# A change to a kernel

A Trainium2 kernel in Tile. Each change is traced through the code before it is run; then its result is given, and at the end why.

## The inputs

From the reference program:

~~~python
D_MODEL = 1024
BATCH = 1
SEQ = 256
DEPTH = 1
N_MEM = 256
D_FF = 2816
NORM_EPS = 1e-6
NEG_INF = -1e30
FORCE_SCORE = 1e4
NSA_HEADS = 8
NSA_GROUPS = 2
NSA_HPG = NSA_HEADS // NSA_GROUPS
NSA_HEAD_DIM = 64
CMP_BLOCK = 32
CMP_STRIDE = 16
CMP_HIDDEN = 256
SEL_BLOCK = 64
SEL_TOPK = 16
WINDOW = 512
WIN_QBLOCK = 128
SEL_QCHUNK = 16
REL_BUCKETS = 32
REL_MAX_DIST = 128
DN_HEADS = 4
DN_HEAD_DIM = 128
DN_CONV = 4
DN_CHUNK = 64
X_HEADS = 4
X_HEAD_DIM = 128
N_BRANCH = 3
NSA_Q = NSA_HEADS * NSA_HEAD_DIM
NSA_KV = NSA_GROUPS * NSA_HEAD_DIM
DN_W = DN_HEADS * DN_HEAD_DIM
X_W = X_HEADS * X_HEAD_DIM
IN_SPLITS = (NSA_Q, 6 * NSA_KV, 3 * NSA_HEADS, 3 * DN_W, DN_HEADS, DN_HEADS, DN_W, X_W)
IN_WIDTH = NSA_Q + 6 * NSA_KV + 3 * NSA_HEADS + 3 * DN_W + 2 * DN_HEADS + DN_W + X_W
DEPTH_2 = 2
D_CONV = D_MODEL // 2
D_POOL = D_MODEL // 2
CONV_K = 31
POOL_WINDOWS = (2, 4, 8, 16)
N_POOL_GROUPS = len(POOL_WINDOWS)
POOL_GROUP = D_POOL // N_POOL_GROUPS
N_BRANCHES = 2
def setup_inputs(seed=0):
    out = dict(first_inputs(seed))
    for name, value in second_inputs(seed + 1).items():
        if name != "x":
            out[name + "_2"] = value
    return out
def setup_inputs(seed=0):
    import zlib
    import numpy as np
    out = dict(_drawn_inputs(seed))
    spreads = {}
    factors = {'ffn1_pre_norm': 2.872,
     'ffn1_post_norm': 4.124,
     'cmp_pos_k': 8.0,
     'dn_out_norm': 3.703,
     'mem_norm': 8.0,
     'mix_post_norm': 4.019,
     'ffn2_pre_norm': 4.852,
     'ffn2_post_norm': 6.469,
     'mixer_norm_g_2': 5.493,
     'b_ada_2': 3.068,
     'conv_b_2': 8.0,
     'conv_ln_g_2': 8.0,
     'conv_ln_b_2': 8.0,
     'b_conv_out_2': 8.0,
     'pool_scale_2': 3.626,
     'ffn_norm_g_2': 3.329,
     'b_router_group_2': 8.0,
     'b_router_expert_2': 8.0}
    for name, (base, spread) in spreads.items():
        noise = np.random.default_rng([zlib.crc32(name.encode()), seed]).standard_normal(out[name].shape)
        drawn = base * np.exp(spread * noise) if base else spread * noise
        out[name] = jnp.asarray(drawn.astype(out[name].dtype))
    for name, factor in factors.items():
        out[name] = (out[name] * factor).astype(out[name].dtype)
    return out
~~~

## The kernel

This version passes the check below. Parts that the changes do not touch are left out, as marked.

~~~python
import ml_dtypes
import numpy as np
from collections import deque
from contextlib import ExitStack
import concourse.bass as bass
import concourse.bacc as bacc
import concourse.tile as tile
from concourse import mybir
from concourse.bass_utils import run_bass_kernel_spmd
F32 = mybir.dt.float32
F32R = mybir.dt.float32r
BF16 = mybir.dt.bfloat16
# ... lines 13 to 16 left out
T = 256
KD = 8
# ... lines 19 to 33 left out
class Packer:
    def __init__(self):
        self.parts = []
        self.off = {}
        self.width = 0
    def add(self, name, arr):
        arr = np.asarray(arr)
        arr = arr.reshape(arr.shape[0], -1)
        if arr.shape[0] < 128:
            arr = np.concatenate([arr, np.zeros((128 - arr.shape[0], arr.shape[1]), np.float32)], 0)
        self.off[name] = (self.width, arr.shape[1])
        self.parts.append(arr)
        self.width += arr.shape[1]
    def array(self):
        return np.ascontiguousarray(np.concatenate(self.parts, 1).astype(np.float32, copy=False))
# ... lines 49 to 66 left out
    same = (i[:, None] // 64) == (i[None, :] // 64)
# ... lines 68 to 92 left out
CAP = 32
MR = 7
W_IN_DN = 1304
def pack(inp):
    I = {n: np.asarray(v) for n, v in inp.items()}
    g = {n: Packer() for n in ("base", "mix", "mixt", "mixb", "l2", "l2b")}
    base, mix = g["base"], g["mix"]
# ... lines 100 to 170 left out
    for l in range(2):
# ... lines 172 to 180 left out
        d[f"ada{l}"] = np.ascontiguousarray(wa.reshape(24, 128, 2048))
# ... lines 182 to 195 left out
class Split:
    def __init__(self, body, raw, hw, eng):
        self.b, self.raw, self.hw, self.eng = body, raw, hw, eng
        self.parts = [None, None]
    def __getitem__(self, i):
        if self.parts[i] is None:
            b, hw = self.b, self.hw
            hi = b.wk.tile([128, 1024], F32R, name="hi", tag="hi", bufs=b.nhl)
            lo = b.wk.tile([128, 1024], F32R, name="lo", tag="lo", bufs=b.nhl)
            src = self.raw[:, i * hw:(i + 1) * hw]
            b.nc.scalar.copy(hi[:, 0:hw], src)
# ... lines 207 to 212 stand in the diff
        nc = tc.nc
        self.es = es
        self.cp = es.enter_context(tc.tile_pool(name="const", bufs=1))
        self.ring = es.enter_context(tc.tile_pool(name="ring", bufs=ring))
        self.seq = deque([self.ring] * ring)
        self.nhl = hl
        self.loeng = nc.vector
        self.keep = es.enter_context(tc.tile_pool(name="keep", bufs=1))
        self.dram = es.enter_context(tc.tile_pool(name="dram", bufs=1, space=bass.MemoryType.DRAM))
        self.tiles = {}
        self.load_consts("base", self.cp)
    def load_consts(self, grp, pool):
        w = sum(x[1] for x in self.off[grp].values())
        t = pool.tile([128, w], self.a["c_" + grp].dtype, name="c_" + grp, bufs=1)
# ... lines 227 to 233 stand in the diff
        self.nw = nw
    def C(self, name, i=None, n=1):
        t = self.tiles[name]
        return t if i is None else t[:, i:i + n]
    S = C
# ... lines 239 to 241 left out
        t = pool.tile([128, 2048], F32, name="raw", tag="raw")
        self.nc.sync.dma_start(t[:, 0:w], ap)
        return t
    def split(self, raw, w=2048, eng=None):
# ... lines 246 to 250 left out
        hi, lo = w[b // 8]
# ... lines 252 to 259 left out
        hi, lo = w
# ... lines 261 to 265 left out
        nc.tensor.matmul(out, lhsT=xh[:, k, tk], rhs=lo[:, c], start=False, stop=False)
        nc.tensor.matmul(out, lhsT=xl[:, k, tk], rhs=hi[:, c], start=False, stop=stop)
    def psw(self, shape, name="w", dt=F32):
        return self.ps.tile(shape, dt, name=name, tag="w", bufs=self.nw)
    def xsplit(self, src, hi, lo):
        nc = self.nc
        nc.scalar.copy(hi, src)
        nc.vector.tensor_tensor(lo, src, hi.bitcast(F32), ALU.subtract)
# ... lines 274 to 295 stand in the diff
            u = self.t1([128, T], "u")
# ... lines 297 to 309 stand in the diff
        self.tiles["half_" + name] = t
        return "half_" + name
    def accs(self):
        return [self.ps.tile([128, 2, T], F32, name=f"acc{i}", tag=f"acc{i}") for i in range(4)]
    def zeros(self, pool):
        zf = pool.tile([128, 1], F32, name="zf", bufs=1)
        self.nc.vector.memset(zf, 0.0)
        self.zr = pool.tile([128, 1], F32R, name="zr", bufs=1)
        self.nc.vector.tensor_copy(self.zr, zf)
    def zero_banks(self, acc):
# ... lines 320 to 343 stand in the diff
            w = self.wslot(a[name + "_gu"][j])
            g = self.psw([128, 2, T], name="gu")
# ... lines 346 to 358 stand in the diff
                if j % 8 == 7:
                    next(side, None)
            if pend is not None:
                down(*pend)
                pend = None
            if j % 2:
                pend = (j // 2, acts)
# ... lines 366 to 376 stand in the diff
    def mem_norm(self, es):
        nc, a = self.nc, self.a
        p = es.enter_context(self.tc.tile_pool(name="memx", bufs=1, reuse_waits="tile"))
        m = p.tile([128, KD, T], F32, name="memx")
        nc.scalar.dma_start(m, a["memT"])
        r = self.rsq(self.sumsq([m[:, k, :] for k in range(KD)], "mss"), 1024, "mr")
        mh = p.tile([128, KD, T], F32R, name="mh")
        ml = p.tile([128, KD, T], F32R, name="ml")
        for k in range(KD):
            u = self.t1([128, T], "u")
            nc.vector.scalar_tensor_tensor(u, m[:, k, :], self.C("mem_norm", k), r, ALU.mult, ALU.mult)
            self.xsplit(u, mh[:, k, :], ml[:, k, :])
        self.memn = (mh, ml)
    def mem_kv(self):
        nc, a = self.nc, self.a
        self.mK = self.b1.tile([128, 4, T], F32, name="mK")
        self.mV = self.b1.tile([128, 2, 512], F32, name="mV")
        for sl in range(2):
            w = self.wslot(a["memk"][sl])
            for i in range(2):
                ps = self.psw([128, T], name="mk")
                self.dense(w, i * KD, self.memn, ps)
                nc.scalar.copy(self.mK[:, sl * 2 + i, :], ps)
        ws = [self.wslot(a["memv"][sl]) for sl in range(2)]
        ps = [self.psw([128, 512], name="mv") for _ in range(2)]
        for k in range(KD):
            for tt in range(2):
                self.mm3t(ps[tt], ws[k // 4][(k % 4) // 2], (k, k % 2), 512, self.memn, tt, k == 0, k == KD - 1)
        for tt in range(2):
            nc.scalar.copy(self.mV[:, tt, :], ps[tt])
# ... lines 407 to 413 stand in the diff
        return self.wk.tile(shape, dt, name=name, tag="m4", bufs=6)
    def m2(self, shape, name, dt=F32):
        return self.wk.tile(shape, dt, name=name, tag="m2", bufs=4)
    def t4(self, shape, name, dt=F32):
        return self.wk.tile(shape, dt, name=name, tag="t4", bufs=self.n4)
    def t2(self, shape, name, dt=F32):
        return self.wk.tile(shape, dt, name=name, tag="t2", bufs=self.n2)
    def t1(self, shape, name, dt=F32):
        return self.wk.tile(shape, dt, name=name, tag="t1", bufs=self.n1)
# ... lines 423 to 438 stand in the diff
            return wk.tile(shape, F32, name=name, bufs=1)
        ws = [self.split(self.load(a["wtok"][s], 1152), 1152) for s in range(2)]
        V = small([128, 2, 256], "V")
        gab = small([128, 2, 32], "gab")
        ps = [self.psw([128, 288], name="tok") for _ in range(2)]
# ... lines 444 to 446 left out
        for tt in range(2):
            nc.vector.tensor_copy(gab[:, tt, :], ps[tt][:, 256:288])
            nc.scalar.copy(V[:, tt, :], ps[tt][:, 0:256])
        th = small([128, 2, 28], "th")
        nc.scalar.activation(th[:, :, 0:24], gab[:, :, 0:24], AF.Tanh, scale=0.5)
        nc.scalar.activation(th[:, :, 24:28], gab[:, :, 28:32], AF.Tanh, scale=0.5)
        sg = small([128, 2, 28], "sgate")
        nc.vector.tensor_scalar(sg, th, 0.5, 0.5, ALU.mult, ALU.add)
        beta = sg[:, :, 24:28]
        z = small([128, 2, 4], "z")
        nc.vector.tensor_tensor(z, gab[:, :, 24:28], C("dtb").unsqueeze(1).to_broadcast([128, 2, 4]), ALU.add)
# ... lines 458 to 501 left out
        ss = self.pc([8, T], "ss8")
        for h in range(8):
            sq = self.t1([128, T], "sq8")
# ... lines 505 to 507 left out
        nc.scalar.activation(r8, ss, AF.Sqrt, bias=C("eps4")[0:8, :], scale=1.0)
# ... lines 509 to 543 left out
        XT, X, MT = [None] * 2, [None] * 2, [None] * 2
# ... lines 545 to 558 left out
            nc.tensor.matmul(pgb, lhsT=C("ones"), rhs=Ald[tt], start=True, stop=True)
# ... lines 560 to 748 left out
        for c in range(4):
            po = self.pn([128, T], "po")
            for tt in range(2):
                nk = (tt + 1) * 128
                P2 = [self.m2([128, 2, 256], "P2") for _ in range(2 if tt else 1)]
                grp = [(b_, g) for b_ in range(2) for g in range(2)]
# ... lines 755 to 780 left out
                nc.vector.tensor_tensor(sm, sm, sg[:, tt, 8:24].rearrange("p (b a c) -> p b a c", b=2, a=2)[:, :, :, c], ALU.mult)
                for b_, g in grp:
# ... lines 783 to 786 left out
                for kt in range(nkt):
                    pT = self.pn([128, 2, 2, 128], "pT")
                    for b_, g in grp:
                        self.tr(pT[:, b_, g, :], Pg[b_][g][:, kt * 128:kt * 128 + 128])
                    t = self.m2([128, 2, 2, 128], "PT")
                    (nc.scalar.copy if kt else nc.vector.tensor_copy)(t, pT)
# ... lines 793 to 796 left out
                PcT = self.e1([15, 2, 128], "PcT")
                nc.scalar.copy(PcT[0:nb], pcT[0:nb])
# ... lines 799 to 806 left out
            self.xsplit(po, nh[:, c, :], nl[:, c, :])
        if dbg:
            dbg("oN", nh.bitcast(F32))
            dbg("oD", dnh.bitcast(F32))
# ... lines 811 to 817 stand in the diff
                nc.tensor.matmul(pl[:, tt, :], lhsT=qm[:, tt * 128:tt * 128 + 128], rhs=self.mK[:, h, :], start=True, stop=True)
            mx = self.wk.tile([128, 2], F32, name="mmx", tag="mmx", bufs=2)
            sm = self.wk.tile([128, 2], F32, name="msm", tag="msm", bufs=2)
            nc.vector.tensor_reduce(mx, pl, AX.X, ALU.max, negate=True)
            nc.vector.tensor_scalar(mx, mx, DN_SCALE, None, ALU.mult)
            P = self.m2([128, 2, 256], "Pm")
            for tt in range(2):
                nc.scalar.activation(P[:, tt, :], pl[:, tt, :], AF.Exp, bias=mx[:, tt:tt + 1], scale=DN_SCALE, accum_out=sm[:, tt:tt + 1])
# ... lines 826 to 837 left out
            self.xsplit(po, mh[:, h, :], ml[:, h, :])
        if dbg:
            dbg("oM", mh.bitcast(F32))
        z4 = self.t4([128, 4, T], "z4")
        pso = self.pc([4, T], "pso")
        for h in range(4):
            sq = self.t1([128, T], "sqo")
            nc.scalar.activation(sq, oT[:, h, :], AF.Square)
            nc.tensor.matmul(pso, lhsT=C("onecol")[:, 7 - h:11 - h], rhs=sq, start=h == 0, stop=h == 3)
        ro = self.t1([4, T], "ro")
        nc.scalar.activation(ro, pso, AF.Sqrt, bias=C("eps")[0:4, :], scale=1.0 / 128)
# ... lines 849 to 866 left out
        def gates(bi):
            G = [self.wk.tile([128, 4, T], F32, name="G", tag="G", bufs=4) for _ in range(2)]
            for c2 in range(4):
                w = self.wslot(a["wbg"][bi * 4 + c2])
                for i in range(2):
                    ps = self.psw([128, T], name="bg")
                    self.dense(w, i * KD, u, ps)
                    nc.scalar.activation(G[c2 // 2][:, (c2 % 2) * 2 + i, :], ps, AF.Tanh, scale=0.5)
            return G
        def branch(n, G, xs):
            for sl in range(2):
                wb = self.wslot(a["wb_" + n][sl])
                for i in range(4):
                    ps = self.psw([128, T], name="br")
# ... lines 881 to 883 left out
                    yield sl, i, t
        G0 = gates(0)
        G2 = gates(2)
        for _ in branch("nsa", G0, (nh, nl)):
# ... lines 888 to 895 left out
        mgh = [self.t4([128, 4, T], "mgh", F32R) for _ in range(2)]
        mgl = [self.t4([128, 4, T], "mgl", F32R) for _ in range(2)]
        for ci in range(KD):
            h_, l_ = mgh[ci // 4][:, ci % 4, :], mgl[ci // 4][:, ci % 4, :]
# ... lines 900 to 905 stand in the diff
            for i in range(2):
# ... lines 907 to 913 stand in the diff
        nc.scalar.activation(ca, C("c"), AF.Silu)
        mod = self.keep.tile([128, 48], F32, name=f"mod{l}")
        for r in range(3):
            acc = self.wk.tile([128, 2048], F32, name="adaacc", tag="adaacc", bufs=1)
            for k in range(KD):
                w = self.load(a[f"ada{l}"][r * KD + k])
                for h in range(2):
                    c = slice(h * 1024, h * 1024 + 1024)
                    if k == 0:
                        nc.vector.tensor_scalar(acc[:, c], w[:, c], ca[:, k:k + 1], None, ALU.mult)
                    else:
                        nc.vector.scalar_tensor_tensor(acc[:, c], w[:, c], ca[:, k:k + 1], acc[:, c], ALU.mult, ALU.add)
                if k < KD - 1:
                    yield
            ps = self.psw([128, 512], "ada")
            for b in range(4):
                nc.tensor.matmul(ps[b * 32:b * 32 + 32], lhsT=C("ones")[:, 0:32], rhs=acc[:, b * 512:b * 512 + 512], start=True, stop=True)
            row = self.wk.tile([128, 512], F32, name="row", tag="row", bufs=1)
            nc.scalar.copy(row, ps)
            pt = self.psw([128, 4, 128], "adat")
            for j in range(4):
                self.tr(pt[:, j, :], row[:, j * 128:j * 128 + 128])
            nc.vector.tensor_copy(mod[:, r * 16:r * 16 + 16].rearrange("p (b j) -> p j b", j=4), pt[:, :, 0:128:32])
            if r == 2:
                nc.vector.tensor_tensor(mod, mod, C(f"b_ada{l}"), ALU.add)
                A = self.keep.tile([128, 16], F32, name=f"modA{l}")
                nc.vector.scalar_tensor_tensor(A[:, 0:8], mod[:, 8:16], 1.0, C(f"mixer_norm_g{l}"), ALU.add, ALU.mult)
                nc.vector.scalar_tensor_tensor(A[:, 8:16], mod[:, 32:40], 1.0, C(f"ffn_norm_g{l}"), ALU.add, ALU.mult)
                self.tiles[f"mod{l}"], self.tiles[f"modA{l}"] = mod, A
            yield
    def extra_ring(self, es, n, name="ringx"):
        p = es.enter_context(self.tc.tile_pool(name=name, bufs=n, reuse_waits="tile"))
        self.seq.extend([p] * n)
        def drop():
# ... lines 948 to 975 stand in the diff
        slots = {}
        def chunk(ci, name, alloc=self.psw):
            if ci // 2 not in slots:
                slots[ci // 2] = self.split(self.pre.pop(ci // 2, None) or self.load(a[f"pin{l}"][ci // 2]))
# ... lines 980 to 984 left out
        acc = self.early.tile([128, 4, T], F32, name="cacc", tag="cacc", bufs=1)
        b2 = self.t1([128, 4], "b2")
        nc.vector.tensor_scalar(b2, C(f"conv_b{l}"), 2.0, None, ALU.mult)
        mu = self.ps.tile([128, T], F32, name="mu", tag="pl")
        def conv():
            for c in range(4):
                nc.vector.tensor_scalar(acc[:, c, :], vp[:, c, 0:T], C(f"conv_w{l}", c * 31), b2[:, c:c + 1], ALU.mult, ALU.add)
                for i in range(1, 31):
                    nc.vector.scalar_tensor_tensor(acc[:, c, :], vp[:, c, i:i + T], C(f"conv_w{l}", c * 31 + i), acc[:, c, :], ALU.mult, ALU.add)
                    if i % 7 == 0:
                        yield
        cv = conv()
        for c in range(4):
            pg = chunk(2 * c, "cg")
            t = self.t1([128, T], "t")
            nc.scalar.activation(t, pg, AF.Tanh, scale=0.5)
# ... lines 1001 to 1004 left out
        for ci in range(16):
            ps = chunk(12 + ci, "gate", self.x4)
            t = self.early.tile([128, T], F32, name="gt", tag="gt", bufs=16)
            nc.scalar.activation(t, ps, AF.Tanh, scale=0.5)
            gt.append(t)
            next(cv, None)
        for _ in cv:
# ... lines 1012 to 1014 left out
        cl = self.early.tile([128, 4, T], F32R, name="cl", bufs=1)
        def norm():
            for c in range(4):
                nc.tensor.matmul(mu, lhsT=C("ones"), rhs=acc[:, c, :], start=c == 0, stop=c == 3)
# ... lines 1019 to 1025 stand in the diff
            yield
            for c in range(4):
                nc.vector.scalar_tensor_tensor(acc[:, c, :], acc[:, c, :], C(f"conv_ln_g{l}", c), r, ALU.mult, ALU.mult)
                nc.scalar.activation(acc[:, c, :], acc[:, c, :], AF.Silu, bias=C(f"conv_ln_b{l}", c))
                self.xsplit(acc[:, c, :], ch[:, c, :], cl[:, c, :])
                yield
        plh = [self.early.tile([128, T], F32R, name="plh", tag="plh", bufs=4) for _ in range(4)]
        pll = [self.early.tile([128, T], F32R, name="pll", tag="pll", bufs=4) for _ in range(4)]
        ln = norm()
        next(ln)
        for g in (3, 2, 1, 0):
# ... lines 1037 to 1039 left out
            nc.scalar.copy(up[:, 16:], ps)
# ... lines 1041 to 1046 left out
            m = self.t1([128, T], "pm")
            nc.gpsimd.tensor_tensor(m[:, 0:16], s[:, 16:32], C("icount")[:, g * 16:g * 16 + 16], ALU.mult)
            nc.gpsimd.tensor_tensor(m[:, 0:16], m[:, 0:16], up[:, 16:32], ALU.subtract)
            nc.vector.scalar_tensor_tensor(m[:, 16:], s[:, 32:], 1.0 / (2 << g), up[:, 32:], ALU.mult, ALU.subtract)
            self.xsplit(m, plh[g], pll[g])
            next(ln, None)
        for _ in ln:
            pass
        self.router_consts(l)
        mh = self.lay.tile([128, KD, T], F32R, name="mh", tag="uh", bufs=1)
# ... lines 1057 to 1060 left out
        for j, ci in enumerate(order):
# ... lines 1062 to 1076 left out
            nc.vector.scalar_tensor_tensor(ml[:, ci, :], g, 0.5, mh[:, ci, :].bitcast(F32), ALU.mult, ALU.subtract)
        rp = self.ps.tile([128, 2, 36], F32, name="rp", tag="pl")
        self.zero(rp.rearrange("p a b -> p (a b)"))
        xt = [[self.x4([128, 4, 128], "xt") for _ in range(2)] for _ in range(2)]
        s4 = self.lay.tile([128, 2, 3], F32, name="s4")
        def sums(n):
            q, c = {3: (0, slice(0, 512)), 6: (1, slice(0, 384)), 7: (2, slice(384, 512))}[n]
            for tt in range(2):
                j = self.early.tile([128, 4, T], F32, name="sqx", tag="cacc", bufs=1).rearrange("p a b -> p (a b)")[:, c]
                nc.scalar.activation(j, xt[tt][n // 4].rearrange("p a b -> p (a b)")[:, c], AF.Square, accum_out=s4[:, tt, q:q + 1])
            if q == 0:
                self.preload(AF.Sqrt, j)
        def route(n):
# ... lines 1090 to 1095 left out
            if n in (3, 6, 7):
                sums(n)
        for sl in range(4):
            w = self.wslot(a[f"pout{l}"][sl])
            for i in range(2):
                n = sl * 2 + i
                ps = self.psw([128, T], "xo")
                for j, k in enumerate(order):
                    self.mm3(ps, w, i * KD + k, (mh, ml), k, j == 0, j == KD - 1)
                nc.vector.scalar_tensor_tensor(x[:, n, :], ps, C(f"mod{l}", 16 + n), x[:, n, :], ALU.mult, ALU.add)
                if n:
# ... lines 1107 to 1115 stand in the diff
        nc.vector.tensor_tensor(self.wra.rearrange("p (k n) -> p k n", n=36), C(f"wr{l}").rearrange("p (k n) -> p k n", n=36),
                                C(f"modA{l}", 8, 8).unsqueeze(2).to_broadcast([128, KD, 36]), ALU.mult)
        ps = self.psw([128, 36], "crow")
        for k in range(KD):
            nc.tensor.matmul(ps, lhsT=C(f"mod{l}", 24 + k).to_broadcast([128, 128]), rhs=C(f"wr{l}")[:, k * 36:k * 36 + 36],
                             start=k == 0, stop=k == KD - 1)
        self.crow = self.lay.tile([128, 36], F32, name="crow")
        nc.vector.tensor_tensor(self.crow, ps, C(f"br{l}"), ALU.add)
    def router(self, rp, xt, s4, l):
        nc, C = self.nc, self.C
        self.uid = 0
        def sm(shape, name=None, dt=F32):
            self.uid += 1
            return self.lay.tile(shape, dt, name=name or f"r{self.uid}")
        def b(v, n):
            return v.unsqueeze(len(v.shape)).to_broadcast(list(v.shape) + [n])
        r = sm([128, 2])
        nc.vector.tensor_reduce(r, s4, AX.X, ALU.add)
        nc.scalar.activation(r, r, AF.Sqrt, bias=C("eps"), scale=1.0 / 1024)
# ... lines 1135 to 1138 left out
        xn = self.lay.tile([128, 2, 1024], F32, name="xn", tag="uh", bufs=1)
        self.xn = [xn[:, tt, :] for tt in range(2)]
        for q in range(2):
            for tt in range(2):
                c = slice(q * 512, q * 512 + 512)
                nc.scalar.activation(self.xn[tt][:, c], xt[tt][q].rearrange("p a b -> p (a b)"), AF.Copy, scale=r[:, tt:tt + 1])
        gl = lg[:, :, 0:4]
        el = lg[:, :, 4:36].rearrange("p t (g j) -> p t g j", g=4)
        def first(v, m, n):
            sh = list(v.shape)
# ... lines 1149 to 1202 left out
        def rest():
            nc.vector.tensor_reduce(pg, eg, AX.X, ALU.add)
            nc.vector.reciprocal(pg, pg)
            e2, w1, w2 = sm([128, 2, 4]), sm([128, 2, 4]), sm([128, 2, 4])
            nc.vector.tensor_tensor(e2, m2, m1, ALU.subtract)
            nc.scalar.activation(e2, e2, AF.Exp)
            nc.vector.tensor_scalar(w1, e2, 1.0, None, ALU.add)
# ... lines 1210 to 1212 left out
            nc.vector.tensor_tensor(w2, w1, e2, ALU.mult)
# ... lines 1214 to 1218 left out
            pcn = self.psw([128, 32], "cnt")
# ... lines 1220 to 1222 left out
            nc.vector.tensor_reduce(cmx, pcn, AX.X, ALU.max)
            self.cmi = self.lay.tile([128, 1], mybir.dt.int32, name="cmi")
            nc.vector.tensor_copy(self.cmi, cmx)
            self.cov = cov
        self.route_rest = rest
# ... lines 1228 to 1248 stand in the diff
            X = []
            for q in range(4):
                ps = self.psw([128, 2, 256], "ga")
                Xq = wk.tile([128, 2, 256], F32, name="Xe", tag="Xe", bufs=4)
                for i in range(2):
                    n = 2 * q + i
                    d = slice(n * 128, n * 128 + 128)
                    for tt in range(2):
                        nc.tensor.matmul(ps[:, i, :], lhsT=self.xn[tt][:, d], rhs=S[tt], start=tt == 0, stop=tt == 1)
                    A, s = C(f"modA{l}", 8 + n), sh[:, n:n + 1]
                    if i:
                        nc.scalar.activation(Xq[:, i, :], ps[:, i, :], AF.Identity, bias=s, scale=A)
# ... lines 1261 to 1270 stand in the diff
                for e in range(NE):
                    ws[e][hf] = self.load(a[f"egu{l}"][NE * p + e, hf])
            pg_ = self.psw([128, 512], "gu")
            for k in range(KD):
                for e in range(NE):
                    nc.tensor.matmul(pg_[e * CAP:e * CAP + CAP], lhsT=X[k // 2][:, k % 2, c0 + e * CAP:c0 + e * CAP + CAP],
# ... lines 1277 to 1279 left out
            pt = self.psw([128, 256 + NE], "sT")
            for tt in range(2):
                Sf = S[tt].rearrange("p e c -> p (e c)")[:, c0:c0 + 128]
                self.tr(pt[:, tt * 128:tt * 128 + 128], Sf)
            for tt in range(2):
                Sf = S[tt].rearrange("p e c -> p (e c)")[:, c0:c0 + 128]
                nc.tensor.matmul(pt[:, 256:256 + NE], lhsT=Sf, rhs=self.cov[:, tt, NE * p:NE * p + NE], start=tt == 0, stop=tt == 1)
            ST = wk.tile([128, T], F32R, name="ST", tag="ST", bufs=2)
            nc.scalar.copy(ST, pt[:, 0:256])
            cw = wk.tile([128, 1], F32, name="cw", tag="cw", bufs=3)
            for e in range(NE):
                nc.vector.tensor_copy(cw[e * CAP:e * CAP + CAP], pt[e * CAP:e * CAP + CAP, 256 + e:257 + e])
            sg = self.t1([128, T], "sg")
            nc.scalar.activation(sg, pg_[:, 0:256], AF.Silu)
            ac = self.t1([128, T], "ac")
            nc.vector.tensor_tensor(ac, sg, pg_[:, 256:512], ALU.mult)
            return ST, cw, ac
        def dn(p, ST, cw, ac):
            wd = [self.load(a[f"edn{l}"][NE * p + e]) for e in range(NE)]
            pt = self.psw([128, 2, 128], "aT")
            for kk in range(2):
                self.tr(pt[:, kk, :], ac[:, kk * 128:kk * 128 + 128])
# ... lines 1302 to 1304 left out
            for hf in range(2):
# ... lines 1306 to 1313 left out
                nc.vector.scalar_tensor_tensor(yl, ps, cw, yh.bitcast(F32), ALU.mult, ALU.subtract)
                yy.append((yh, yl))
            return ST, yy
        def scat(p, ST, yy):
            for n in range(KD):
                o = acc[n // 2][:, n % 2, :]
# ... lines 1320 to 1325 left out
        for p in range(NP):
# ... lines 1327 to 1329 left out
            if p == 0:
                acc = self.accs()
                for t in acc:
# ... lines 1333 to 1337 left out
        for n in range(KD):
            nc.vector.scalar_tensor_tensor(x[:, n, :], acc[n // 2][:, n % 2, :], C(f"mod{l}", 40 + n), x[:, n, :], ALU.mult, ALU.add)
        seq, m = self.seq, self.mring
        self.seq = deque(q for q in seq if q is not m)
        if nxt is not None:
            nxt()
# ... lines 1344 to 1349 stand in the diff
        with self.tc.If(rv > CAP):
            h = [wk.tile([128, 2, T], F32, name="Xe", tag="Xe", bufs=4) for _ in range(4)]
            for n in range(KD):
                ps = self.psw([128, T], "ovt")
                for tt in range(2):
                    d = slice(n * 128, n * 128 + 128)
                    self.tr(ps[:, tt * 128:tt * 128 + 128], self.xn[tt][:, d])
                nc.vector.tensor_scalar(h[n // 2][:, n % 2, :], ps, C(f"modA{l}", 8 + n), C(f"mod{l}", 24 + n), ALU.mult, ALU.add)
            ov = wk.tile([128, 2, 32], F32, name="ov", bufs=1)
            nc.vector.tensor_scalar(ov, self.pos, CAP + 0.5, None, ALU.is_gt)
            nc.vector.tensor_tensor(ov, ov, self.cov, ALU.mult)
            for e in range(32):
                wg = [self.load(a[f"egu{l}"][e, hf]) for hf in range(2)]
                wd = self.load(a[f"edn{l}"][e])
                pr_ = self.psw([128, T], "ovr")
                for tt in range(2):
                    nc.tensor.matmul(pr_[:, tt * 128:tt * 128 + 128], lhsT=ov[:, tt, e:e + 1].to_broadcast([128, 128]),
                                     rhs=C("ident"), start=True, stop=True)
                ro = self.t1([128, T], "ovrow")
                nc.vector.tensor_copy(ro, pr_)
                at = []
                for j in range(2):
                    pu = self.psw([128, 2, T], "ovu")
# ... lines 1373 to 1376 left out
                    sg = self.t1([128, T], "ovs")
                    nc.scalar.activation(sg, pu[:, 0, :], AF.Silu)
                    nc.vector.tensor_tensor(sg, sg, ro, ALU.mult)
                    ac = wk.tile([128, T], F32, name="ova", tag="ova", bufs=2)
                    nc.vector.tensor_tensor(ac, sg, pu[:, 1, :], ALU.mult)
                    at.append(ac)
                for n in range(KD):
                    py = self.psw([128, T], "ovy")
# ... lines 1385 to 1400 stand in the diff
            self.load_consts("l2b", p)
            self.extra_ring(es, extra)
            self.pre = {}
            def prefetch(l, n):
                for i in range(n):
                    self.pre[i] = self.load(self.a[f"pin{l}"][i])
            for l in ls:
# ... lines 1408 to 1432 stand in the diff
    arrays, aps = {}, {}
    for n, arr in d.items():
        arrays[f"in_{n}_dram"] = arr
        aps[n] = nc.dram_tensor(f"in_{n}_dram", arr.shape, mybir.dt.from_np(arr.dtype), kind="ExternalInput").ap()
    out = nc.dram_tensor("out_0_dram", (128, KD, T), F32, kind="ExternalOutput").ap()
    with tile.TileContext(nc, schedule_with_timeline_sim=True) as tc:
        body(tc, aps, off, out)
# ... lines 1440 to 1442 left out
~~~

## The check

Each version is built for the chip and then run in the instruction-level simulator with its race detector on. The run must end, and the outputs must be finite and agree with the reference within bounds. A version can fail by a data race, a semaphore race, a deadlock, NaN or inf, wrong values, a read of memory that it has not written, or a refusal by the build. The simulator fills memory that was never written with NaN and refuses most reads of bytes that still belong to an earlier tile. Tile gives a tile its slot at its first write; tiles of one tag take their slots in the order in which the code first writes them, while other ready work may be reordered; a deadlock over slots is found when the kernel is built.

## Change 1, to the kernel above

~~~diff
--- before.py
+++ after.py
@@ -207,6 +207,22 @@
             self.eng.tensor_tensor(lo[:, 0:hw], src, hi[:, 0:hw].bitcast(F32), ALU.subtract)
             self.parts[i] = (hi, lo)
         return self.parts[i]
+class Sums:
+    def __init__(self, body, n, name, preload=None):
+        self.b, self.n, self.i, self.name, self.pre = body, n, 0, name, preload
+        self.ss = body.psw([128, T], name=name)
+    def add(self, x):
+        b = self.b
+        sq = b.wk.tile([128, T], F32, name="sq", tag="sq", bufs=2) if b.sqs else b.t1([128, T], "sq")
+        b.nc.scalar.activation(sq, x, AF.Square)
+        b.nc.tensor.matmul(self.ss, lhsT=b.C("ones"), rhs=sq, start=self.i == 0, stop=self.i == self.n - 1)
+        self.i += 1
+        if self.i == self.pre:
+            b.preload(AF.Sqrt, sq)
+    def step(self, k, x):
+        self.add(x)
+        if self.i == self.n:
+            self.r = self.b.rsq(self.ss, 1024, self.name + "r")
 class Body:
     def __init__(self, tc, a, off, es, ring=4, hl=3):
         self.tc, self.nc, self.a, self.off = tc, tc.nc, a, off
@@ -227,7 +243,8 @@
         self.nc.scalar.dma_start(t, self.a["c_" + grp])
         for n, (o, ww) in self.off[grp].items():
             self.tiles[n] = t[:, o:o + ww]
-    def phase(self, name, es, n1=6, nw=4):
+    def phase(self, name, es, n1=6, nw=4, sqs=True):
+        self.sqs = sqs
         self.wk = es.enter_context(self.tc.tile_pool(name=name, bufs=2, reuse_waits="tile"))
         self.ps = es.enter_context(self.tc.tile_pool(name=name + "ps", bufs=1, space=PSUM, reuse_waits="tile"))
         self.n1 = n1
@@ -274,22 +291,17 @@
     def rsq(self, ss_ps, n, name, eps="eps"):
         nc = self.nc
         s = self.t1([128, T], name + "s")
-        r = self.wk.tile([128, T], F32, name=name, tag="rr", bufs=1)
+        r = self.keep.tile([128, T], F32, name=name, tag="rr", bufs=1)
         nc.scalar.activation(s, ss_ps, AF.Sqrt, bias=self.C(eps), scale=1.0 / n)
         nc.vector.reciprocal(r, s)
         return r
     def sumsq(self, chunks, name):
+        st = Sums(self, len(chunks), name)
+        for c in chunks:
+            st.add(c)
+        return st.ss
+    def normed(self, x, gain, r):
         nc = self.nc
-        ss = self.psw([128, T], name=name)
-        n = len(chunks)
-        for k, c in enumerate(chunks):
-            sq = self.t1([128, T], "sq")
-            nc.scalar.activation(sq, c, AF.Square)
-            nc.tensor.matmul(ss, lhsT=self.C("ones"), rhs=sq, start=k == 0, stop=k == n - 1)
-        return ss
-    def normed(self, x, gain, name):
-        nc = self.nc
-        r = self.rsq(self.sumsq([x[:, k, :] for k in range(KD)], name + "ss"), 1024, name + "r")
         uh = self.b1.tile([128, KD, T], F32R, name="uh", tag="uh")
         ul = self.b1.tile([128, KD, T], F32R, name="ul", tag="ul")
         for k in range(KD):
@@ -297,13 +309,26 @@
             nc.vector.scalar_tensor_tensor(u, x[:, k, :], self.S(gain, k), r, ALU.mult, ALU.mult)
             self.xsplit(u, uh[:, k, :], ul[:, k, :])
         return uh, ul
-    def postnorm(self, x, h, gain, name):
+    def scaled(self, gain):
         nc = self.nc
-        r = self.rsq(self.sumsq(h, name + "ss"), 1024, name + "r")
+        uh = self.b1.tile([128, KD, T], F32R, name="uh", tag="uh")
+        ul = self.b1.tile([128, KD, T], F32R, name="ul", tag="ul")
+        def step(k, x):
+            nc.scalar.activation(uh[:, k, :], x, AF.Copy, scale=self.S(gain, k))
+            nc.vector.scalar_tensor_tensor(ul[:, k, :], x, self.S(gain, k), uh[:, k, :].bitcast(F32), ALU.mult, ALU.subtract)
+        return (uh, ul), step
+    def postnorm(self, x, h, ss, gain, name, steps=()):
+        nc = self.nc
+        r = self.rsq(ss, 1024, name + "r")
         for k in range(KD):
             t = self.t1([128, T], "t")
             nc.vector.scalar_tensor_tensor(t, h[k], self.S(gain, k), r, ALU.mult, ALU.mult)
             (nc.vector if k % 3 == 2 else nc.gpsimd).tensor_tensor(x[:, k, :], t, x[:, k, :], ALU.add)
+            for f in steps:
+                f(k, x[:, k, :])
+    def preload(self, func, dep):
+        d = self.wk.tile([128, 1], F32, name="pre", tag="pre", bufs=2)
+        self.nc.scalar.activation(d, dep[:, 0:1], func)
     def half(self, name):
         t = self.keep.tile([128, KD], F32, name="half_" + name)
         self.nc.vector.tensor_scalar(t, self.C(name), 0.5, None, ALU.mult)
@@ -320,24 +345,30 @@
         self.zeros(self.wk)
         for t in acc:
             self.zero(t.rearrange("p a b -> p (a b)"))
-    def ffn(self, x, name, side=None, extra=8):
+    def ffn(self, x, name, u, r, steps, side=None, extra=8):
         with ExitStack() as es:
             self.extra_ring(es, extra)
             self.phase(name, es)
-            self.ffn_body(x, name, side)
-    def ffn_body(self, x, name, side, mid=None):
+            return self.ffn_body(x, name, u, r, steps, side)
+    def ffn_body(self, x, name, u, r, steps, side, mid=None):
         nc, a = self.nc, self.a
-        u = self.normed(x, name + "_pre_norm", name + "p")
         acc = self.accs()
         NH = a[name + "_gu"].shape[0]
         self.zero_banks(acc)
-        def down(jj, acts):
+        gain = self.half(name + "_post_norm")
+        def down(jj, acts, st=None):
             w = self.wslot(a[name + "_dn"][jj])
             for n in range(KD):
                 for i in range(2):
                     j = 2 * jj + i
                     out = acc[n // 2][:, n % 2, :]
                     self.mm3(out, w, i * KD + n, acts[i], 0, False, j == NH - 1 and n % 2 == 1)
+                if st and n % 2 and n > 1:
+                    for i in range(2):
+                        st.add(acc[n // 2 - 1][:, i, :])
+            if st:
+                for i in range(2):
+                    st.add(acc[KD // 2 - 1][:, i, :])
         pend = None
         acts = []
         for j in range(NH):
@@ -346,13 +377,16 @@
             for half in range(2):
                 for k in range(KD):
                     self.mm3(g[:, half, :], w, half * KD + k, u, k, k == 0, k == KD - 1)
+            gr = self.wk.tile([128, 2, T], F32, name="gr", tag="gr", bufs=2)
+            nc.vector.tensor_tensor(gr, g, r.unsqueeze(1).to_broadcast([128, 2, T]), ALU.mult)
             sg = self.t1([128, T], "sg")
-            nc.scalar.activation(sg, g[:, 0, :], AF.Silu)
+            nc.scalar.activation(sg, gr[:, 0, :], AF.Silu)
             ac = self.t1([128, T], "ac")
-            nc.vector.tensor_tensor(ac, sg, g[:, 1, :], ALU.mult)
+            nc.gpsimd.tensor_tensor(ac, sg, gr[:, 1, :], ALU.mult)
             ah = self.wk.tile([128, 1, T], F32R, name="ah", tag="ah", bufs=5)
             al = self.wk.tile([128, 1, T], F32R, name="al", tag="al", bufs=5)
-            self.xsplit(ac, ah[:, 0, :], al[:, 0, :])
+            nc.scalar.copy(ah[:, 0, :], ac)
+            nc.gpsimd.tensor_tensor(al[:, 0, :], ac, ah[:, 0, :].bitcast(F32), ALU.subtract)
             acts.append((ah, al))
             if side is not None:
                 next(side, None)
@@ -366,11 +400,12 @@
                 acts = []
             if j == 3 and mid:
                 mid()
-        down(*pend)
         for _ in side or ():
             pass
+        st = Sums(self, KD, name + "qss", preload=2)
+        down(*pend, st)
         h = [acc[n // 2][:, n % 2, :] for n in range(KD)]
-        self.postnorm(x, h, self.half(name + "_post_norm"), name + "q")
+        self.postnorm(x, h, st.ss, gain, name + "q", steps())
     def dense(self, w, b0, x, out, kn=KD):
         for k in range(kn):
             self.mm3(out, w, b0 + k, x, k, k == 0, k == kn - 1)
@@ -407,7 +442,7 @@
     def pc(self, shape, name, dt=F32):
         return self.ps.tile(shape, dt, name=name, tag="c", bufs=3)
     def e1(self, shape, name, dt=F32):
-        return self.wk.tile(shape, dt, name=name, tag="e1", bufs=3)
+        return self.wk.tile(shape, dt, name=name, tag="e1", bufs=2)
     def pn(self, shape, name, dt=F32):
         return self.ps.tile(shape, dt, name=name, tag="n", bufs=2)
     def m4(self, shape, name, dt=F32):
@@ -423,16 +458,16 @@
     def tr(self, out, in_, ident=None):
         n = in_.shape[0]
         self.nc.tensor.transpose(out, in_, self.C("ident")[0:n, 0:n])
-    def mixer(self, x, dbg=None):
+    def mixer(self, x, r, steps, dbg=None):
         with ExitStack() as es:
             self.phase("mixer", es, nw=3)
             self.load_consts("mix", self.wk)
             self.load_consts("mixb", self.wk)
             self.n4, self.n2, self.n1 = 8, 7, 3
-            self.mixer_body(x, dbg)
-    def mixer_body(self, x, dbg):
+            self.mixer_body(x, r, steps, dbg)
+    def mixer_body(self, x, r, steps, dbg):
         nc, a, C = self.nc, self.a, self.C
-        u = self.normed(x, "mix_pre_norm", "mp")
+        u = self.normed(x, "mix_pre_norm", r)
         uh, ul = u
         wk = self.wk
         def small(shape, name):
@@ -811,7 +846,7 @@
         mh, ml = self.m4([128, 4, T], "mh", F32R), self.m4([128, 4, T], "ml", F32R)
         for h in range(4):
             ps = wchunk(22 + h, "mq")
-            qm = self.wk.tile([128, T], F32, name="qm", tag="qm", bufs=3)
+            qm = self.wk.tile([128, T], F32, name="qm", tag="qm", bufs=2)
             nc.scalar.copy(qm, ps)
             pl = self.pn([128, 2, 256], "plm")
             for tt in range(2):
@@ -900,6 +935,7 @@
             nc.scalar.mul(h_, mg[ci], 0.5)
             nc.vector.scalar_tensor_tensor(l_, mg[ci], 0.5, h_.bitcast(F32), ALU.mult, ALU.subtract)
         hs = []
+        st = Sums(self, KD, "mqss", preload=2)
         for sl in range(4):
             w = self.wslot(a["wout"][sl])
             ps = (self.pc if sl < 2 else self.pn)([128, 2, T], "ho")
@@ -907,7 +943,11 @@
                 for k in range(KD):
                     self.mm3(ps[:, i, :], w, i * KD + k, (mgh[k // 4], mgl[k // 4]), k % 4, k == 0, k == KD - 1)
                 hs.append(ps[:, i, :])
-        self.postnorm(x, hs, "mix_post_norm", "mq")
+                if len(hs) > 2:
+                    st.add(hs[len(hs) - 3])
+        st.add(hs[-2])
+        st.add(hs[-1])
+        self.postnorm(x, hs, st.ss, "mix_post_norm", "mq", steps())
     def ada(self, l):
         nc, a, C = self.nc, self.a, self.C
         ca = self.keep.tile([128, KD], F32, name=f"ca{l}")
@@ -948,28 +988,23 @@
             self.seq = deque(q for q in self.seq if q is not p)
         es.callback(drop)
         return p
-    def modnorm(self, x, l, which):
-        nc, C = self.nc, self.C
-        r = self.rsq(self.sumsq([x[:, k, :] for k in range(KD)], "nss"), 1024, "nr")
-        sh = C(f"mod{l}")[:, which * 24:which * 24 + 8]
-        for k in range(KD):
-            u = self.t1([128, T], "u")
-            nc.vector.scalar_tensor_tensor(u, x[:, k, :], C(f"modA{l}", which * 8 + k), r, ALU.mult, ALU.mult)
-            yield k, u, sh[:, k:k + 1]
-    def mixer2(self, x, l, dbg=None):
+    def mixer2(self, x, l, r, dbg=None):
         with ExitStack() as es:
             self.early = es.enter_context(self.tc.tile_pool(name=f"l{l}early", bufs=2, reuse_waits="tile"))
-            self.phase(f"l{l}mix", es, n1=6, nw=3)
+            self.phase(f"l{l}mix", es, n1=4, nw=3)
             self.loeng = self.nc.gpsimd
-            self.mixer2_body(x, l, dbg)
+            self.mixer2_body(x, l, r, dbg)
             self.loeng = self.nc.vector
     def x4(self, shape, name):
         return self.ps.tile(shape, F32, name=name, tag="x4", bufs=4)
-    def mixer2_body(self, x, l, dbg):
+    def mixer2_body(self, x, l, r, dbg):
         nc, a, C, wk = self.nc, self.a, self.C, self.wk
         uh = self.lay.tile([128, KD, T], F32R, name="uh", tag="uh", bufs=1)
         ul = wk.tile([128, KD, T], F32R, name="ul", tag="ul", bufs=1)
-        for k, z, sh in self.modnorm(x, l, 0):
+        for k in range(KD):
+            z = self.t1([128, T], "u")
+            nc.vector.scalar_tensor_tensor(z, x[:, k, :], C(f"modA{l}", k), r, ALU.mult, ALU.mult)
+            sh = C(f"mod{l}", k)
             nc.scalar.activation(uh[:, k, :], z, AF.Identity, bias=sh)
             nc.vector.scalar_tensor_tensor(ul[:, k, :], z, sh, uh[:, k, :].bitcast(F32), ALU.add, ALU.subtract)
         u = (uh, ul)
@@ -1019,7 +1054,7 @@
             ss = self.psw([128, T], "vss")
             for c in range(4):
                 nc.vector.scalar_tensor_tensor(acc[:, c, :], mu, -1.0 / 512, acc[:, c, :], ALU.mult, ALU.add)
-                sq = self.t1([128, T], "sq")
+                sq = wk.tile([128, T], F32, name="sq", tag="sq", bufs=2)
                 nc.scalar.activation(sq, acc[:, c, :], AF.Square)
                 nc.tensor.matmul(ss, lhsT=C("ones"), rhs=sq, start=c == 0, stop=c == 3)
             r = self.rsq(ss, 512, "lr", "eps4")
@@ -1107,9 +1142,6 @@
                     route(n - 1)
         route(KD - 1)
         self.router(rp, xt, s4, l)
-    def preload(self, func, dep):
-        d = self.wk.tile([128, 1], F32, name="pre", tag="pre", bufs=2)
-        self.nc.scalar.activation(d, dep[:, 0:1], func)
     def router_consts(self, l):
         nc, C = self.nc, self.C
         self.wra = self.lay.tile([128, KD * 36], F32, name="wra")
@@ -1228,21 +1260,21 @@
     def zero(self, ap):
         self.nc.tensor.matmul(ap, lhsT=self.zr.to_broadcast([128, 128]), rhs=self.zr.to_broadcast([128, ap.shape[1]]), start=True, stop=False)
     def onehots(self, b):
-        S = [self.lay.tile([128, 8, CAP], F32, name="S", tag="S", bufs=4) for _ in range(2)]
+        S = [self.lay.tile([128, 8, CAP], F32, name="S", tag="S", bufs=3) for _ in range(2)]
         for tt in range(2):
             self.nc.vector.tensor_tensor(S[tt], self.pos[:, tt, 8 * b:8 * b + 8].unsqueeze(2).to_broadcast([128, 8, CAP]),
                                          self.C("iota1").unsqueeze(1).to_broadcast([128, 8, CAP]), ALU.is_equal)
         return S
-    def moe(self, x, l, nxt=None):
+    def moe(self, x, l, nxt, st):
         with ExitStack() as es:
             self.mring = self.extra_ring(es, MR, "ringm")
-            self.phase(f"l{l}moe", es, n1=3)
-            self.moe_body(x, l, nxt)
-    def moe_body(self, x, l, nxt):
+            self.phase(f"l{l}moe", es, n1=3, sqs=False)
+            return self.moe_body(x, l, nxt, st)
+    def moe_body(self, x, l, nxt, st):
         nc, a, C, wk = self.nc, self.a, self.C, self.wk
         pos = self.pos
         sh = C(f"mod{l}")[:, 24:32]
-        st = {}
+        grp = {}
         NE = 128 // CAP
         def gather(b):
             S = self.onehots(b) if b else self.S0
@@ -1261,10 +1293,10 @@
                     else:
                         nc.vector.tensor_scalar(Xq[:, i, :], ps[:, i, :], A, s, ALU.mult, ALU.add)
                 X.append(Xq)
-            st[b] = (S, X)
+            grp[b] = (S, X)
         def up(p):
             b = p // 2
-            S, X = st[b]
+            S, X = grp[b]
             c0 = (p % 2) * 128
             ws = [[None, None] for _ in range(NE)]
             for hf in range(2):
@@ -1344,6 +1376,12 @@
         rest, self.seq = self.seq, deque([m] * MR)
         self.overflow(x, l)
         self.seq = rest
+        st = self.sums("lss")
+        for k in range(KD):
+            st.step(k, x[:, k, :])
+        return st.r
+    def sums(self, name):
+        return Sums(self, KD, name)
     def overflow(self, x, l):
         nc, a, C, wk = self.nc, self.a, self.C, self.wk
         rv = nc.values_load(self.cmi[0:1, 0:1], min_val=0, max_val=512)
@@ -1385,16 +1423,15 @@
                     for j in range(2):
                         nc.tensor.matmul(py, lhsT=wd[:, j * 1024 + n * 128:j * 1024 + n * 128 + 128], rhs=at[j], start=j == 0, stop=j == 1)
                     nc.vector.scalar_tensor_tensor(x[:, n, :], py, C(f"mod{l}", 40 + n), x[:, n, :], ALU.mult, ALU.add)
-    def final(self, x, out):
+    def final(self, x, r, out):
         nc, C = self.nc, self.C
         with ExitStack() as es:
             self.phase("final", es)
-            r = self.rsq(self.sumsq([x[:, k, :] for k in range(KD)], "fss"), 1024, "fr")
-            o = self.wk.tile([128, KD, T], F32, name="fo", bufs=1)
             for k in range(KD):
-                nc.vector.scalar_tensor_tensor(o[:, k, :], x[:, k, :], C("final", k), r, ALU.mult, ALU.mult)
-            nc.sync.dma_start(out, o)
-    def layers(self, x, ls=(0, 1), extra=8):
+                o = self.t1([128, T], "fo")
+                nc.vector.scalar_tensor_tensor(o, x[:, k, :], C("final", k), r, ALU.mult, ALU.mult)
+                nc.sync.dma_start(out[:, k, :], o)
+    def layers(self, x, r, ls=(0, 1), extra=8):
         with ExitStack() as es:
             p = es.enter_context(self.tc.tile_pool(name="l2c", bufs=1, reuse_waits="tile"))
             self.load_consts("l2", p)
@@ -1408,25 +1445,38 @@
                 with ExitStack() as e2:
                     self.lay = e2.enter_context(self.tc.tile_pool(name=f"lay{l}", bufs=1, reuse_waits="tile"))
                     self.zeros(self.lay)
-                    self.mixer2(x, l)
-                    self.moe(x, l, (lambda: prefetch(l + 1, 6)) if l + 1 in ls else None)
+                    self.mixer2(x, l, r)
+                    r = self.moe(x, l, (lambda: prefetch(l + 1, 6)) if l + 1 in ls else None, None)
+            return r
 def body(tc, a, off, out):
     nc = tc.nc
     with ExitStack() as es:
         B = Body(tc, a, off, es)
         x = B.keep.tile([128, KD, T], F32, name="x")
-        nc.scalar.dma_start(x, a["xT"])
+        for k in range(0, KD, 2):
+            nc.scalar.dma_start(x[:, k:k + 2, :], a["xT"][:, k:k + 2, :])
+        def to_ffn(name):
+            B.u, f = B.scaled(name + "_pre_norm")
+            B.st = B.sums(name + "p")
+            return f, B.st.step
+        def to_next():
+            B.st = B.sums("nss")
+            return (B.st.step,)
         with ExitStack() as e1:
             B.b1 = e1.enter_context(tc.tile_pool(name="b1", bufs=1))
             with ExitStack() as e2:
                 B.extra_ring(e2, 6)
                 B.phase("ffn1", e2)
-                B.ffn_body(x, "ffn1", B.ada(0), lambda: B.mem_norm(e2))
+                steps = to_ffn("ffn1")
+                for k in range(KD):
+                    for f in steps:
+                        f(k, x[:, k, :])
+                B.ffn_body(x, "ffn1", B.u, B.st.r, to_next, B.ada(0), lambda: B.mem_norm(e2))
                 B.mem_kv()
-            B.mixer(x)
-            B.ffn(x, "ffn2", B.ada(1))
-        B.layers(x)
-        B.final(x, out)
+            B.mixer(x, B.st.r, lambda: to_ffn("ffn2"))
+            B.ffn(x, "ffn2", B.u, B.st.r, to_next, B.ada(1))
+        r = B.layers(x, B.st.r)
+        B.final(x, r, out)
 def kernel(**inputs):
     d, off = pack(inputs)
     nc = bacc.Bacc("TRN2", target_bir_lowering=False, num_devices=1)
~~~

### Trace

1. The hunks in diff order.
- `Sums`: one `psw` tile (PSUM tag "w"), a square into tag "sq" or "t1", a ones-matmul per `add`; `step` calls `rsq` on the last add.
- `phase`: new flag `sqs`.
- `rsq`: `r` moves from `self.wk` to `self.keep`, tag "rr", still `bufs=1`.
- `sumsq`, `normed`: built on `Sums`; `r` is passed in.
- `scaled`, `postnorm`: write hi/lo of gain*x and run `steps` per chunk. `preload` is moved.
- `ffn_body`: the norm factor is now applied after the gate/up matmul through tag "gr" (bufs 2). GpSimd takes two products, and `down` feeds `Sums`.
- `e1` and `qm` drop to 2 slots.
- Mixer: takes `r`, with `Sums` over `hs`.
- `mixer2`: takes `r`, n1 falls to 4, own "sq" tag.
- MoE: "S" drops to 3 slots, `st` becomes `grp`, and a sum is taken after overflow.
- `final`, `layers`, `body`: x is loaded in four DMAs, `r` is handed on, and output is written per chunk.

2. New operands. `gr` is SBUF, written by VectorE from `g` (one PSUM input) and a broadcast `r` in SBUF. The GpSimd product reads `sg` and `gr[:, 1, :]`, both SBUF. The GpSimd subtract reads `ac` and `ah`, also SBUF. The Trainium skill's PSUM page bars GpSimd from PSUM only, so these stand.

3. PSUM banks in ffn1. `accs()` gives four tiles of 2*256*4 = 2048 bytes, one bank each. Tag "w" with nw=4 gives four more, total 8. The first `Sums` holds one "w" slot until its `rsq` reads it, before the j loop needs g. The closing `Sums` holds one while `down` needs no "w" slot. The `to_next` sum takes a second. No bank is short.

4. Does `down` let `st.add` read an accumulator before its last matmul? At n=3 it reads `acc[0]`, chunks 0 and 1, whose final matmuls were issued at n=0 and n=1 with i=1. At n=7 it reads `acc[2]`, and after the loop `acc[3]`. Eight adds equal KD, so `start` falls on i=0 and `stop` on i=7. Every chunk is complete in code order, and Tile records the read-after-write.

5. Is the algebra of ffn kept? `scaled` gives u = x*gain without r. r is per token, that is per free column and equal on all partitions because the sum is through `ones`. Multiplying the matmul result by r broadcast over the two halves commutes. Values hold.

6. Who holds `r` now, and for how long? In `body`, the ffn1 steps run k=0..7. At i=8, `self.r = self.b.rsq(...)` writes tile r1 in keep/"rr". Its readers are `nc.vector.tensor_tensor(gr, g, r.unsqueeze(1)..., ALU.mult)` for each j in `range(NH)`. With D_FF 2816 in chunks of 128, NH is 22, so r1 is read for j=0..21. Before the change, `normed` consumed `r` before the loop began.

7. Is another "rr" tile written inside that span? `ffn_body` contains `if j == 3 and mid: mid()`, and ffn1 passes `lambda: B.mem_norm(e2)`. `mem_norm` calls `self.rsq(self.sumsq(...), 1024, "mr")`. That makes r2 in the same keep pool and tag with `bufs=1`. Its first write, `nc.vector.reciprocal(r, s)`, needs r1's slot. A tile is released only after all its accessors, and r1's include the `gr` writes of j=4..21. Those are traced after `mem_norm`.

8. Could reordering let j=4..21 run ahead so r1 is freed? The matmuls of j=4 need only `u`, weights and a "w" slot, so g4 can be made. `gr`(4) can then be written, and likewise `gr`(5). `gr`(6) needs the slot of `gr`(4), whose readers are the Silu into `sg`(4) and the GpSimd product into `ac`(4).

9. Can `sg`(4) be written? It is a tag "t1" tile (n1=6). In the code, `mem_norm` puts these "t1" tiles ahead of it: `mrs` from `rsq`, then eight `u` tiles. Tiles of one tag are first written in code order. The first `u` is written by `scalar_tensor_tensor(u, m[:, k, :], ..., r, ...)` with r2 as an operand, so it cannot be written before r2. `sg`(4) must come after all eight.

10. Closing the loop: r2's write waits for r1's release. That release waits for `gr`(6) through `gr`(21). `gr`(6) waits for `sg`(4), which waits in "t1" behind `mem_norm`'s `u`(0..7). `u`(0) waits for r2. No edge depends on timing. Does the move to `sq` help? It removes squares from "t1", yet `mrs` and `u` remain there. Does a larger slot count help? "t1" order is independent of how many of its six slots are free, and the "rr" count is exactly 1. The cycle stands at the first `mem_norm`.

11. The same question for the other `rsq` calls. In `postnorm` of ffn1, the last reader of the old `r` is j=21, traced before, so the slot frees. In `to_next`, the new `r` comes after the eighth postnorm multiply. `mixer` consumes `r` in `normed` early. ffn2 has `mid=None`, and the printed lines of its side generator `ada(1)` make no `rsq` call. `mixer2` uses `r` for eight `z` tiles before `rsq(ss, 512, "lr", "eps4")`. Only ffn1 overlaps.

12. Other reductions. "S" at 3: each `onehots` pair takes two, and the order of gathers is in left-out lines, so nothing is decided. `e1` and `qm` at 2 show one live tile at a time in the printed uses. `final` cycles six "t1" slots, each freed by its output DMA. In `moe`, `st` is overwritten by `self.sums("lss")`, and the eight steps follow `overflow`, so x is final.

13. Weighing: x chunks, accumulators and operands are covered. The SBUF total cannot be formed from the printed lines. The slot cycle of step 10 needs no particular schedule and would be met while the scheduler allots slots at build. The forecast is a deadlock over the single "rr" slot, between r1 read through j=21 and r2 requested after j=3.

Verdict before the run: it deadlocks (chance of passing: 4 in 100).

### Result

The version deadlocked.

~~~text
DeadlockException: Deadlock detected!
Tile mr_531 (needed by I-533, InstReciprocal from kernel.py::296) is waiting for a slot of tag 'rr' of pool 'keep' (bufs=1); all of that tag's slots are held by ffn1pr_129.
Tile gr_831 (needed by I-832, InstTensorTensor from kernel.py::381) is waiting for a slot of tag 'gr' (without tag= or offset=, a tile's tag is its name) of pool 'ffn1' (bufs=2); all of that tag's slots are held by gr_627, gr_758.
Tile hi_1076 (needed by I-1078, InstTensorCopy from kernel.py::206) is waiting for a slot of tag 'hi' (without tag= or offset=, a tile's tag is its name) of pool 'ffn1' (bufs=3); all of that tag's slots are held by hi_1069, hi_847, hi_854.
Tile raw_1533 (needed by I-1534, InstDMACopy from kernel.py::260) is waiting for a slot of tag 'raw' (without tag= or offset=, a tile's tag is its name) of pool 'ring' (bufs=4); all of that tag's slots are held by raw_1067, raw_1125, raw_1402, raw_1475.
Tile raw_1820 (needed by I-1821, InstDMACopy from kernel.py::260) is waiting for a slot of tag 'raw' (without tag= or offset=, a tile's tag is its name) of pool 'ringx' (bufs=6); all of that tag's slots are held by raw_1198, raw_1271, raw_1329, raw_1606, raw_1692, raw_1750.
If the tiles on a line above must be live at the same time, raise bufs= for their tag or give some of them another tag.
  line 1488, in kernel: with tile.TileContext(nc, schedule_with_timeline_sim=True) as tc:
~~~

## Trying a fix

Steps 6 to 10 found this fault: `mr_531`, written by the `reciprocal` in `rsq`, waits for the single `rr` slot that `ffn1pr_129` holds. The `gr`, `hi` and `raw` lines are the stalled followers. The repair must keep the short-lived factor of `mem_norm` out of `rr`, without needing more space.

~~~diff
--- before.py
+++ after.py
@@ -289,8 +289,8 @@
         nc.scalar.copy(hi, src)
         nc.vector.tensor_tensor(lo, src, hi.bitcast(F32), ALU.subtract)
-    def rsq(self, ss_ps, n, name, eps="eps"):
+    def rsq(self, ss_ps, n, name, eps="eps", short=False):
         nc = self.nc
         s = self.t1([128, T], name + "s")
-        r = self.keep.tile([128, T], F32, name=name, tag="rr", bufs=1)
+        r = s if short else self.keep.tile([128, T], F32, name=name, tag="rr", bufs=1)
         nc.scalar.activation(s, ss_ps, AF.Sqrt, bias=self.C(eps), scale=1.0 / n)
         nc.vector.reciprocal(r, s)
@@ -415,5 +415,5 @@
         m = p.tile([128, KD, T], F32, name="memx")
         nc.scalar.dma_start(m, a["memT"])
-        r = self.rsq(self.sumsq([m[:, k, :] for k in range(KD)], "mss"), 1024, "mr")
+        r = self.rsq(self.sumsq([m[:, k, :] for k in range(KD)], "mss"), 1024, "mr", short=True)
         mh = p.tile([128, KD, T], F32R, name="mh")
         ml = p.tile([128, KD, T], F32R, name="ml")
~~~

The reciprocal in `mem_norm` now overwrites its own `t1` tile, so `ffn1pr` alone keeps `rr` through j=21. That `t1` tile stays live over eight `u` tiles, which cycle through the other five slots and wait for nothing traced later. No tile or byte is added. The remaining risk is a fault the early deadlock hid, such as the three `S` slots, which rest partly on left-out lines. Chance of passing: 85 in 100.

The patched version passed the check.

The run confirms that the build, the values and the race checks pass; the patched version was not run on a chip. The patch cures the fault: the two factors no longer share a slot. It gives up one of six "t1" slots while `mem_norm` runs its `u` tiles. The cause's "The `gr`, `hi` and `raw` lines are the stalled followers" is wrong: by step 10, the wait of `gr` is a link of the cycle.

## Why change 1 failed

A tile gives back its slot only after its last access, read or write, so two tiles of one tag with `bufs=1` cannot both be live, and a later tile must not be needed before the earlier one's last access can run. The rule comes from how Tile allots slots, and the deadlock is found at build. Before the change, `normed` used up the ffn1 `r` before the loop, so it was dead when `mem_norm` asked for its own.

On a chip. The build stops while the instructions are being ordered, so no program exists and nothing reaches a chip.

The trace in hindsight. The forecast was right. Step 7 decided it by finding the `mem_norm` call inside the loop, and steps 8 to 10 closed the cycle. Step 1 slips twice. It says "`sumsq`, `normed`: built on `Sums`", but only `sumsq` builds one; `normed` just takes `r`. It also says "GpSimd takes two products", but GpSimd takes one product, into `ac`, and one subtraction, into `al`, as step 2 has it. The 22 trips of step 6 rest on a chunk width inferred from `D_FF`, as the packing lines are left out; the cycle needs only trips up to j=6. Step 12 left the "S" order to unprinted lines, and step 13 left the space total unformed; the patched version keeps the "S" count and adds no tile, so those doubts are settled for this check.

To carry over. When a value is kept live across a loop instead of being used up before it, look for every other tile of its pool and tag written inside that loop, including through a callback such as `mid`, and count them against `bufs`.
